# A change to a kernel

A Trainium2 kernel in Tile. Each change is traced through the code before it is run; then its result is given, and at the end why.

## The inputs

From the reference program:

~~~python
D_MODEL = 1024
BATCH = 1
SEQ = 1024
DEPTH = 1
HEAD_DIM = 64
HEADS_PER_GROUP = 4
DILATED_GROUPS = ((128, 1), (512, 4), (2048, 16))
N_ATTN_GROUPS = len(DILATED_GROUPS)
N_ATTN_HEADS = N_ATTN_GROUPS * HEADS_PER_GROUP
ATTN_WIDTH = N_ATTN_HEADS * HEAD_DIM
ATTN_OUT_WIDTH = HEADS_PER_GROUP * HEAD_DIM
BLOCK = 128
N_BUCKETS = 32
MAX_DISTANCE = 2048
NEG_INF = -1e30
SSM_GROUP = 16
SSM_WIDTH = 512
SSM_GROUPS = SSM_WIDTH // SSM_GROUP
SSM_STATE = 64
DT_MIN = 1e-3
DT_MAX = 1e-1
D_FF = 2816
EPS = 1e-6
IN_WIDTH = 3 * ATTN_WIDTH + SSM_WIDTH + 2 * D_MODEL
kernel_name = "hybrid_dilated_attn_s5_macaron"
~~~

The reference program's inputs, by name, type and shape:

~~~text
x: float32 [1, 1024, 1024]
ffn1_norm: float32 [1, 1024]
ffn1_w_gate: float32 [1, 1024, 2816]
ffn1_w_up: float32 [1, 1024, 2816]
ffn1_w_down: float32 [1, 2816, 1024]
mix_norm: float32 [1, 1024]
w_in: float32 [1, 1024, 4864]
gate_bias: float32 [1, 2048]
rel_bias_table: float32 [32, 12]
ssm_a_re: float32 [1, 32, 64]
ssm_a_im: float32 [1, 32, 64]
ssm_log_dt: float32 [1, 32]
ssm_b_re: float32 [1, 32, 64, 16]
ssm_b_im: float32 [1, 32, 64, 16]
ssm_c_re: float32 [1, 32, 16, 64]
ssm_c_im: float32 [1, 32, 16, 64]
ssm_d: float32 [1, 512]
ssm_w_glu: float32 [1, 512, 1024]
w_attn_branch: float32 [1, 256, 1024]
w_ssm_branch: float32 [1, 512, 1024]
w_out: float32 [1, 1024, 1024]
ffn2_norm: float32 [1, 1024]
ffn2_w_gate: float32 [1, 1024, 2816]
ffn2_w_up: float32 [1, 1024, 2816]
ffn2_w_down: float32 [1, 2816, 1024]
final_norm: float32 [1024]
~~~

## The kernel

This version passes the check below. Parts that the changes do not touch are left out, as marked.

~~~python
import math
from contextlib import ExitStack
import numpy as np
import concourse.bass as bass
import concourse.tile as tile
from concourse import mybir
from concourse._compat import with_exitstack
F32 = mybir.dt.float32
F32R = mybir.dt.float32r
I32 = mybir.dt.int32
AF = mybir.ActivationFunctionType
OP = mybir.AluOpType
AX = mybir.AxisListType
S = 1024
D = 1024
KD = 8
NT = 8
FF = 2816
NF = FF // 128
EPS = 1e-6
# ... lines 21 to 28 left out
class _Recorder:
    def __init__(self, engine, ops):
        self._engine, self._ops = engine, ops
    def __getattr__(self, name):
        f = getattr(self._engine, name)
        return lambda *a, **k: self._ops.append(lambda: f(*a, **k))
@with_exitstack
def tile_layer(ctx: ExitStack, tc: tile.TileContext, w, out: bass.AP, taps=None):
    nc = tc.nc
    ctx.enter_context(tc.manual_schedule())
    consts = ctx.enter_context(tc.tile_pool(name="consts", bufs=1))
    sb = ctx.enter_context(tc.tile_pool(name="sb", bufs=1))
    ps = ctx.enter_context(tc.tile_pool(name="ps", bufs=1, space=bass.MemoryType.PSUM))
    dram = ctx.enter_context(tc.tile_pool(name="dram", bufs=1, space=bass.MemoryType.DRAM))
    V, A, G, P = nc.vector, nc.scalar, nc.gpsimd, nc.tensor
    def bank(i):
        return ps.tile([128, 512], F32, name=f"bank{i}", tag=f"bank{i}")
    def slot(name, dt=F32):
        return sb.tile([128, 1024], dt, name=name, tag="g", bufs=41)
    def half_slot(name):
        return sb.tile([128, 512], F32, name=name, tag="h", bufs=15)
    def two(name):
        t = slot(name)
        return t[:, :512], t[:, 512:]
    def dt_(shape, name):
        return dram.tile(list(shape), F32, name=name)
    def split(hi, lo, src, scale=None, e=None):
        if scale is None:
            A.copy(out=hi, in_=src)
            (e or V).tensor_tensor(out=lo, in0=src, in1=hi.bitcast(F32), op=OP.subtract)
        else:
            A.activation(out=hi, in_=src, func=AF.Copy, scale=scale)
            V.scalar_tensor_tensor(lo, src, scale, hi.bitcast(F32), op0=OP.mult, op1=OP.subtract)
    pid = half_slot("pid")[:, :128]
    G.iota(pid, pattern=[[1, 128]], base=0, channel_multiplier=-1, allow_small_or_imprecise_dtypes=True)
    ident = consts.tile([128, 128], F32, name="ident")
    V.tensor_scalar(ident, pid, 0.0, None, op0=OP.is_equal)
    gains = consts.tile([128, 3, KD], F32, name="gains")
    gbias = consts.tile([128, 16], F32, name="gbias")
    loads, makes = [], []
    st = {"load": 0, "pre": 0, "make": 0, "use": 0, "ahead": 4, "rb": 4, "pre_ahead": 2}
    raws, units = {}, {}
    def load_to(n):
        while st["load"] < min(n, len(loads)):
            raws[st["load"]] = loads[st["load"]]()
            st["load"] += 1
    def pump(to):
        to = min(to, len(makes))
        while st["make"] < to:
            while st["pre"] < min(st["make"] + st["pre_ahead"], len(makes)):
                need, pre = makes[st["pre"]][:2]
                load_to(need)
                if pre:
                    pre()
                st["pre"] += 1
            units[st["make"]] = makes[st["make"]][2]()
            st["make"] += 1
            nx = makes[min(st["make"], len(makes) - 1)]
            load_to(nx[0] + min(st["rb"], nx[3]))
    def next_unit(ahead=None):
        n = st["use"]
        st["use"] += 1
        pump(n + 1 + (st["ahead"] if ahead is None else ahead))
        return units.pop(n)
    def pair(name):
        t = slot(name, F32R)
        return t[:, :512], t[:, 512:]
    def plain(dma):
        i = len(loads)
# ... lines 98 to 101 left out
        def make():
            hi, lo = slot("whi", F32R), slot("wlo", F32R)
            split(hi, lo, raws.pop(i), None, G)
            return hi, lo
        loads.append(load)
        makes.append((i + 1, None, make, 9))
    def small(src):
        i = len(loads)
        def load():
            r = half_slot("araw")
            nc.sync.dma_start(out=r, in_=src)
            return r
        def make():
            p = pair("ap")
            split(p[0], p[1], raws.pop(i))
            return p
        loads.append(load)
        makes.append((i + 1, None, make, 9))
# ... lines 120 to 123 left out
    def mm3(pt, lhs, rhs, start, stop, more=False):
        P.matmul(pt, lhsT=lhs[0], rhs=rhs[0], start=start, stop=False, skip_group_check=more)
        P.matmul(pt, lhsT=lhs[0], rhs=rhs[1], start=False, stop=False, skip_group_check=more)
        P.matmul(pt, lhsT=lhs[1], rhs=rhs[0], start=False, stop=stop, skip_group_check=more)
    HALF = (slice(0, 512), slice(512, 1024))
    def proj(pt, u, rhs, off=0, step=128, k0=0, k1=None):
        n = len(rhs)
        for k in range(k0, n if k1 is None else k1):
            kk = slice(off + step * k, off + step * k + 128)
            mm3(pt, (u[0][:, kk], u[1][:, kk]), rhs[k], k == 0, k == n - 1)
# ... lines 134 to 140 stand in the diff
        if dve:
            V.tensor_tensor_reduce(o, x, x, 1.0, 0.0, OP.mult, OP.add, acc)
        else:
            A.activation(out=o, in_=x, func=AF.Square, accum_out=acc)
        if i == 3:
            (V if t > 3 else G).tensor_scalar(acc, acc, 1.0 / D, EPS, op0=OP.mult, op1=OP.add)
# ... lines 147 to 152 stand in the diff
            E.tensor_scalar(m, r, r, z, op0=OP.mult, op1=OP.mult)
            E.tensor_scalar(r, m, 1.5, r, op0=OP.add, op1=OP.mult)
    pend = []
    def settle(left=0):
        while len(pend) > left:
            pend.pop(0)()
    def norm_to(t):
        h, i = divmod(t, 4)
        V.tensor_scalar(XN[t], X[t], SS[h][:, 1, i:i + 1], None, op0=OP.mult)
    def rstd_first(h, i0, i1, E):
        y, r, m, _, z = (SS[h][:, i, i0:i1] for i in range(5))
        E.tensor_scalar(y, y, 1.0 / D, EPS, op0=OP.mult, op1=OP.add)
        E.tensor_scalar(z, y, -0.5, None, op0=OP.mult)
        E.tensor_scalar(r.bitcast(I32), y.bitcast(I32), -0.5, float(0x5F3759DF), op0=OP.mult, op1=OP.add)
        for _ in range(3):
            E.tensor_tensor(out=m, in0=r, in1=r, op=OP.mult)
            E.tensor_tensor(out=m, in0=m, in1=z, op=OP.mult)
            if E is V:
                E.scalar_tensor_tensor(r, m, 1.5, r, op0=OP.add, op1=OP.mult)
            else:
                E.tensor_scalar(m, m, 1.5, None, op0=OP.add)
                E.tensor_tensor(out=r, in0=m, in1=r, op=OP.mult)
    def norm_act(t):
        h, i = divmod(t, 4)
        A.activation(out=XN[t], in_=X[t], func=AF.Copy, scale=SS[h][:, 1, i:i + 1])
    def turned(h, k, b):
        pt = bank(b)
        for i in range(4):
            P.transpose(pt[:, i * 128:(i + 1) * 128], XN[4 * h + i][:, k * 128:(k + 1) * 128], ident)
        return pt
    def h_seven(h, gi, banks, H, pts=None):
        def put(name, k, f, e=None):
            p = pair(name)
# ... lines 186 to 206 stand in the diff
                del XN[i]
            return
        t2 = [slot("t2") for _ in range(2)]
# ... lines 210 to 252 stand in the diff
    def seven(ap, c0):
        c = {}
        def load(d2):
            def f():
                r = slot("wraw").rearrange("p (k c) -> p k c", k=4)
                src = ap[512 * d2:512 * d2 + 512, c0:c0 + 256].rearrange("(k p) c -> p k c", p=128)
                nc.sync.dma_start(out=r, in_=src)
                c[f"a1{d2 + 1}"], c[f"a2{d2 + 1}"] = r[:, :, :128], r[:, :, 128:]
                return None
            return f
        def comb(name, a, b, op, into=None):
            def f():
                o = c[into] if into else half_slot(name).rearrange("p (k c) -> p k c", k=4)
                V.tensor_tensor(out=o, in0=c[a], in1=c[b], op=op)
                c[name] = o
            return f
        pre = {"S2": (comb("S1", "a21", "a22", OP.add), comb("S2", "S1", "a11", OP.subtract)),
               "S3": (comb("S3", "a21", "a11", OP.subtract, "a21"),),
               "S4": (comb("S4", "a12", "S2", OP.subtract, "S2"),)}
        def make(name):
            def f():
                p = pair("wp")
                pv = [x.rearrange("p (k c) -> p k c", k=4) for x in p]
                split(pv[0], pv[1], c[name])
                if name == "S1":
                    del c["S1"]
                return p
            return f
        return load(0), load(1), {n: ((lambda fs=pre[n]: [f() for f in fs]) if n in pre else None, make(n))
                                  for n in SEVEN}
    def seven_units(ms):
        i, us = len(loads), ms[:HEADS]
        for d in range(2):
            loads.extend(m[d] for m in us)
        for x, n in enumerate(FIRST):
            makes.extend((i + (j + 1 if x == 0 else len(us) + j + 1),) + m[2][n] + (min(x, 1) * 0,)
                         for j, m in enumerate(us))
        i = len(loads)
# ... lines 291 to 304 stand in the diff
        for k in range(4):
            kk = slice(128 * k, 128 * k + 128)
            mm3(pt, (a[0][:, kk], a[1][:, kk]), b[k], new and k == 0, k == 3, not new)
            if k == 1:
                yield MID
    class Stores(list):
        def extend(self, items):
            list.extend(self, [(2, o, t, None) for o, t in items])
        def add(self, o, t, then=None):
            self.append((2, o, t, then))
        def step(self):
            new = [(n - 1, *r) for n, *r in self]
            self[:] = [x for x in new if x[0] > 0]
            for n, o, t, then in new:
                if n <= 0:
                    nc.sync.dma_start(out=o, in_=t)
                    if then:
                        then()
# ... lines 323 to 332 stand in the diff
                A.activation(out=s1, in_=pt, func=AF.Copy, scale=scale(m))
            return s1
        def plus(m, o, pt, t):
            if scale(m) is None:
# ... lines 337 to 381 stand in the diff
                emit(m, (0, 0), pa, None)
                yield
            py = bank(b2)
            yield from product(py, next_unit(), H["T1"], True)
            used(m, "T1")
            s2 = half_slot("s2")
            plus(m, s2, py, s1)
            yield
            pz = bank(b1)
            yield from product(pz, next_unit(), H["T3"], True)
            used(m, "T3")
            emit(m, (1, 1), pz, s2)
            yield
            yield from product(py, next_unit(), H["b22"], False)
            used(m, "b22")
            emit(m, (0, 1), py, s1)
            yield
            yield from product(pz, next_unit(), H["T4"], False)
# ... lines 400 to 416 stand in the diff
                    A.activation(out=t, in_=pt, func=AF.Silu)
# ... lines 418 to 436 stand in the diff
                    if o == "S1":
                        ab["S1"], ab["S2"] = two("S12")
                    elif o not in ab:
                        ab[o] = half_slot(o)
                    G.tensor_tensor(out=ab[o], in0=ab[a], in1=ab[b], op=op)
                    store(o)
                return f
            def store(*names):
                late.extend((aD[c, LEFT.index(n)], ab[n]) for n in names)
            store((0, 0), (1, 0), (1, 1))
            slow.extend((tt("S1", (0, 1), (1, 1), OP.add), tt("S2", "S1", (0, 0), OP.subtract),
                         tt((0, 1), (0, 0), (0, 1), OP.subtract), tt("S4", (1, 0), "S2", OP.subtract)))
        def each():
# ... lines 450 to 456 stand in the diff
    LEFT = ((0, 0), (1, 0), "S2", "S1", "S4", (0, 1), (1, 1))
    def down_units(d, n, left):
        ev, od, t1 = {}, {}, {}
        def load(x, c, r):
            def f():
                x[c] = slot("wraw")
                nc.sync.dma_start(out=x[c], in_=d[128 * r:128 * r + 128, :])
            return f
        def tt(o, a, b, op):
            return lambda: G.tensor_tensor(out=o(), in0=a(), in1=b(), op=op)
        def t1_(c):
            def f():
                t1[c] = half_slot("T1")
                G.tensor_tensor(out=t1[c], in0=od[c][:, HALF[1]], in1=ev[c][:, HALF[0]], op=OP.subtract)
            return f
        for m in range(7):
            for c in range(n):
# ... lines 474 to 477 left out
                if m < 2:
                    loads.append(load((ev, od)[m], c, 2 * c + m))
                pre = {1: tt(e(1), o(1), e(1), OP.subtract), 2: tt(e(0), e(1), e(0), OP.add), 3: t1_(c),
                       4: tt(e(0), o(0), e(0), OP.subtract)}.get(m)
                raw = (e(0), o(0), e(0), lambda c=c: t1.pop(c), lambda c=c: od.pop(c)[:, HALF[1]], e(1),
                       lambda c=c: ev.pop(c)[:, HALF[0]])[m]
                def make(raw=raw):
                    p = pair("wp")
                    split(p[0], p[1], raw())
                    return p
                makes.append((len(loads), pre, make, 9))
                left(m, c)
    def down(n, src, scale, before, after, flag=None, tail=4):
        U1, U2, U4 = [{} for _ in range(3)]
        pts, late = {}, min(4, n - 1)
# ... lines 493 to 496 left out
        def onto(t, hh, v):
            V.scalar_tensor_tensor(X[t][:, HALF[hh]], v, scale, X[t][:, HALF[hh]], op0=OP.mult, op1=OP.add)
        def prod(m, side, new, tail, fin, first=None):
            U = {}
            def acc(c, i):
                wu, a = U[c]
                if new and c == 0:
                    pts[side, i] = bank(4 * side + i)
                tt = slice(128 * i, 128 * i + 128)
                mm3(pts[side, i], (a[0][:, tt], a[1][:, tt]), wu, new and c == 0, c == n - 1, not new)
            for c in range(n - tail):
                U[c] = next_unit(), next_unit()
                for i in range(4):
                    acc(c, i)
                del U[c]
                if first:
                    first(c)
                yield
            for i in range(4):
                if first:
                    first(n - tail + i)
                for c in range(n - tail, n):
                    if i == 0:
                        U[c] = next_unit(), next_unit()
                    acc(c, i)
                fin(i, pts[side, i])
                yield
        def keep1(i, pt):
            U1[i], U2[i] = two("U")
            A.copy(out=U1[i], in_=pt)
        def keep(U):
            def f(i, pt):
                if i not in U:
                    U[i], U[i + 1] = two("U")
                V.tensor_tensor(out=U[i], in0=pt, in1=U1[i], op=OP.add)
            return f
# ... lines 533 to 535 left out
        def mix0(c):
            if c < 4:
                onto(c, 0, pts.pop((0, c)))
                before(c, 0)
                onto(c, 1, U1.pop(c))
        def x1(c):
            if c == 0:
                load_x_(1)
            if late <= c < late + 4:
                i = c - late
                onto(4 + i, 1, U4.pop(i))
                onto(4 + i, 0, U2.pop(i))
# ... lines 548 to 556 left out
        yield from prod(0, 0, True, 1, keep1)
        yield from prod(1, 0, False, 1, lambda i, pt: None)
        yield from prod(2, 1, True, 1, keep(U2))
        yield from prod(3, 1, False, 1, keep(U4), x0)
        yield from prod(4, 1, False, 4, end0, mix0)
        if flag is not None:
            flag.append(True)
        yield from prod(5, 0, True, 1, lambda i, pt: onto(4 + i, 1, pt), x1)
        yield from prod(6, 0, False, tail, end1, x1_done)
    def when(flag, gen):
        while not flag:
            yield
        yield from gen
    Ed = dt_((12, 128, 384), "Ed")
    def later(n, gen):
        for _ in range(n):
            yield
        yield from gen
    E1 = dt_((12, 384), "E1")
    def bias_tables():
        for g, d in enumerate(DIL):
            tab = consts.tile([4, NB], F32, name=f"tab{g}")
            A.dma_start(out=tab, in_=w["rel_bias_table"][:, 4 * g:4 * g + 4].rearrange("b h -> h b"),
                        allow_slow_non_contiguous=True)
            e = half_slot("e")[:4, :384]
            G.memset(e, NEG)
            s = 0
            while s <= 128:
                b, s1 = _bucket(s * d), s
                while s1 < 128 and _bucket((s1 + 1) * d) == b:
                    s1 += 1
                V.tensor_copy(out=e[:, 255 - s1:256 - s], in_=tab[:, b:b + 1].to_broadcast([4, s1 - s + 1]))
                s = s1 + 1
            yield
            A.dma_start(out=E1[4 * g:4 * g + 4], in_=e)
            del e
            yield
        for _ in range(3):
            yield
        for h in range(12):
            A.dma_start(out=Ed[h], in_=E1[h:h + 1, :].to_broadcast([128, 384]))
            yield
# ... lines 599 to 619 left out
    def s5_base():
# ... lines 621 to 625 left out
        A.dma_start(out=raw[:, 0], in_=w["ssm_a_re"][0].rearrange("(p a) n -> p (a n)", a=2))
        A.dma_start(out=raw[:, 1], in_=w["ssm_a_im"][0].rearrange("(p a) n -> p (a n)", a=2))
        ld = sb.tile([16, 2], F32, name="ld", tag="ld")
        A.dma_start(out=ld, in_=w["ssm_log_dt"][0].rearrange("(p a) -> p a", a=2))
        A.dma_start(out=DC, in_=w["ssm_d"][0].rearrange("(u p) -> p u", p=128), allow_slow_non_contiguous=True)
# ... lines 631 to 637 left out
        pt = bank(7)
# ... lines 639 to 644 left out
        V = _Recorder(nc.vector, ops)
        ct = half_slot("ct")
        def tt(o, a, b, op):
            V.tensor_tensor(out=o, in0=a, in1=b, op=op)
# ... lines 649 to 682 left out
        k, r, r2, s, c, b1 = z[6], z[7], z[8], z[9], z[10], z[11]
# ... lines 684 to 703 left out
        V.tensor_scalar(c, c, 1.0, None, op0=OP.add)
        V.tensor_copy(out=zi[1], in_=k)
        V.tensor_scalar(zi[2], zi[1], 1, None, op0=OP.bitwise_and)
        V.tensor_copy(out=b1, in_=zi[2])
        V.tensor_scalar(zi[2], zi[1], 2, None, op0=OP.bitwise_and)
        ss, sc = z[12], z[13]
        V.tensor_copy(out=ss, in_=zi[2])
        tt(sc, ss, b1, OP.add)
        V.tensor_scalar(ss, ss, -1.0, 1.0, op0=OP.mult, op1=OP.add)
        V.tensor_scalar(z[14], sc, 1.0, None, op0=OP.is_ge)
        V.tensor_scalar(sc, sc, 3.0, None, op0=OP.is_lt)
# ... lines 715 to 724 left out
        are, aim = PW[:, 0, :, 1], PW[:, 1, :, 1]
# ... lines 726 to 738 left out
        V.reciprocal(out=den, in_=den)
# ... lines 740 to 783 left out
        V.tensor_copy(out=AIS[:, 1], in_=AW[:, 1, :, 0])
        V.tensor_reduce(out=DEL, in_=ident.rearrange("p (g c) -> p c g", c=16), axis=AX.X, op=OP.add)
# ... lines 786 to 806 left out
    def s5_tile(ut):
# ... lines 808 to 815 left out
        U = slot("U").rearrange("p (g x) -> p g x", g=8)
# ... lines 817 to 820 left out
        W, CA = two("W"), slot("CA")
# ... lines 822 to 825 left out
        for o, X_, lo, sg in ((W, BB, 0, 1), (CAv, CT, 1, -1)):
# ... lines 827 to 855 left out
        V.tensor_copy(out=ks[:, 144:256], in_=pk[:, 16:128])
# ... lines 857 to 890 left out
        E = m12[:, 256:384].rearrange("p (i q k) -> p i q k", i=2, q=4)
        V.tensor_copy(out=E[:, :, :, 0:15], in_=Vr[:, :, :, 0:15, T5 - 1])
# ... lines 893 to 901 left out
        t2 = half_slot("t2")[:, :480].rearrange("p (q k m) -> p q k m", q=4, k=15)
# ... lines 903 to 915 left out
        pts = (bank(6), bank(7))
# ... lines 917 to 934 left out
    def s5_all():
        for ut in range(4):
            for _ in s5_tile(ut):
                late5.step()
                yield
        while len(saved) < 22:
            yield
        fetch(0, "vqk")
        late5.flush()
        done["s5"] = 4
# ... lines 945 to 956 left out
    def attention():
        I, SS, PP, EX = {}, {}, {}, {}
        def nk(it, b):
            return 256 if (it % 3 == 0 and b > 0) or (it % 3 == 1 and b % 2) else 128
        def scores(it, b):
# ... lines 962 to 967 left out
            pts = [t[:, 256 * (b % 2):256 * (b % 2) + n] for t in I["pts"]]
# ... lines 969 to 988 left out
        def turn(it, b):
# ... lines 990 to 1086 left out
        V.tensor_tensor(out=nat(M, 4), in0=nat(R[0][:, 0], 4), in1=vw(R[1][:, 0], 4), op=OP.max)
        V.tensor_tensor(out=nat(M, 16), in0=nat(M, 16), in1=vw(R[2][:, 0], 16), op=OP.max)
        for g, d in enumerate(DIL):
            V.tensor_tensor(out=nat(Eg[:, g], d), in0=vw(R[g][:, 0], d), in1=nat(M, d), op=OP.subtract)
        A.activation(out=Eg, in_=Eg, func=AF.Exp)
# ... lines 1092 to 1094 left out
        V.tensor_tensor(out=nat(M, 4), in0=nat(R[0][:, 1], 4), in1=vw(R[1][:, 1], 4), op=OP.add)
        V.tensor_tensor(out=nat(M, 16), in0=nat(M, 16), in1=vw(R[2][:, 1], 16), op=OP.add)
        V.reciprocal(out=M, in_=M)
# ... lines 1098 to 1131 left out
        for _ in range(6):
# ... lines 1133 to 1141 left out
    MATS = [("u", 0), ("u", 1)] + [(n, g) for g in range(3) for n in "qkv"] + [("g", i) for i in range(8)]
    saved = set()
    def mixer_units():
        wi = w["w_in"][0]
        ms = [seven(wi, {"q": 0, "k": 768, "v": 1536, "u": 2304, "g": 2816}[n] + 256 * i) for n, i in MATS]
        seven_units(ms)
    def project(H, second_half, freed):
        tiles, late = {}, Stores()
        def emit(m, blk, pt, t):
# ... lines 1151 to 1192 left out
            def f(r):
                rv = r.rearrange("p (k a c) -> p k a c", k=4, a=2)
                for a in range(2):
                    nc.sync.dma_start(out=rv[:, :, a, :], in_=gl.rearrange("(k p) c -> p k c", p=128)
                                      [:, :, 512 * a + 128 * o:512 * a + 128 * o + 128])
# ... lines 1198 to 1205 left out
    MS = {}
    def tanh_half(o, x):
        A.activation(out=o, in_=x, func=AF.Tanh, scale=0.5)
    def gated(o, pt, t):
        V.scalar_tensor_tensor(o, t, 1.0, pt, op0=OP.add, op1=OP.mult)
# ... lines 1211 to 1266 left out
    def out_operands(wo):
        wr = {}
        def load(k):
            def f():
                wr[k] = slot("wraw")
                nc.sync.dma_start(out=wr[k], in_=wo[128 * k:128 * k + 128, :])
            return f
        def left(k, h):
            def make():
                p = pair("ap")
                split(p[0], p[1], raw_m[k // 2].pop((k % 2, h)))
                return p
            makes.append((len(loads), None, make, 9))
        def right(k, hh):
            def make():
                p = pair("wp")
                split(p[0], p[1], wr[k][:, HALF[hh]])
                if hh:
                    del wr[k]
                return p
            makes.append((len(loads), None, make, 9))
        for k in range(KD):
            loads.append(load(k))
# ... lines 1290 to 1292 left out
        for k in range(KD):
            left(k, 1)
    def out_product(src, before, after, flag):
        W, L, pts = {}, {}, {}
# ... lines 1297 to 1300 left out
        def acc(hh, i, k):
            if k == 0:
                pts[hh, i] = bank(4 * hh + i if flag == [] else i)
            tt = slice(128 * i, 128 * i + 128)
            mm3(pts[hh, i], (L[k][0][:, tt], L[k][1][:, tt]), W[k, hh], k == 0, k == KD - 1)
        def done_(t, hh):
            V.tensor_tensor(out=X[t][:, HALF[hh]], in0=pts.pop((hh, t % 4)), in1=X[t][:, HALF[hh]], op=OP.add)
            (after if hh else before)(t, hh)
        tail = 2
        for k in range(KD):
            if k == 1:
                load_x_(0)
            W[k, 0], W[k, 1], L[k] = next_unit(), next_unit(), next_unit()
            if k < KD - tail:
# ... lines 1315 to 1318 left out
                del L[k]
        for i in range(4):
            for hh in range(2):
                for k in range(KD - tail, KD):
# ... lines 1323 to 1325 left out
        L.clear()
        flag.append(True)
        for hh in range(2):
            tail = 4 if hh else 1
            for k in range(KD):
                if hh == 0:
                    L[k] = next_unit(2)
                    if k == 1:
                        load_x_(1)
                if k < KD - tail:
                    for i in range(4):
                        acc(hh, i, k)
                    del W[k, hh]
                    if hh:
                        del L[k]
                        pump(st["make"] + 1)
                    yield
            for i in range(4):
                for k in range(KD - tail, KD):
                    acc(hh, i, k)
                done_(4 + i, hh)
                if hh:
                    pump(st["make"] + 1)
                if hh or i == 3:
                    yield
            for k in range(KD - tail, KD):
                del W[k, hh]
    def attn_out():
# ... lines 1354 to 1359 left out
        for m in range(8):
            if m % 4 == 0:
                wa = next_unit()
# ... lines 1363 to 1365 left out
            ms, gm = MS.pop(m), ga.pop(m)
            for h in range(2):
                pa = bank((2 * m + h) % 4)
                proj(pa, wa, [tuple(x[:, HALF[h]] for x in oT[i]) for i in range(2)], 128 * (m % 4), 512)
                g = raw_m[m // 2][m % 2, h] = gm[:, HALF[h]]
                gated(g, pa, g)
                G.tensor_tensor(out=g, in0=g, in1=ms[:, HALF[h]], op=OP.add)
            yield
    X1, X2 = dt_((8, 128, 1024), "X1"), dt_((8, 128, 1024), "X2")
    def run(main, *side, often=()):
        side = list(side)
        for x in main:
            for s in list(side):
                if (x != MID or s in often) and next(s, "end") == "end":
                    side.remove(s)
        return side
    pace = [2]
    def fast(gen):
        n = 0
        while True:
            n += pace[0]
            while n >= 8:
                n -= 8
                if next(gen, "end") == "end":
                    return
            yield
    def drain(side):
        while side:
            for s in list(side):
                if next(s, "end") == "end":
                    side.remove(s)
# ... lines 1397 to 1400 left out
        for i in range(4):
            X[4 * h + i] = slot("x")
            nc.sync.dma_start(out=X[4 * h + i], in_=xin[4 * h + i])
    load_x(0)
    nc.sync.dma_start(out=gains[:, 0], in_=w["ffn1_norm"][0].rearrange("(k p) -> p k", p=128),
                      allow_slow_non_contiguous=True)
    ffn_units(1)
# ... lines 1408 to 1415 stand in the diff
        gain_in(1, "mix_norm")
        gain_in(2, "ffn2_norm")
        G.dma_start(out=gbias, in_=w["gate_bias"][0].rearrange("(m p) -> p m", p=128), allow_slow_non_contiguous=True)
        yield
    def sq_first(t, hh):
        squares(t, HALF[hh], 3)
# ... lines 1422 to 1430 stand in the diff
            settle(1)
# ... lines 1432 to 1475 stand in the diff
              when(half0, later(13, h_seven(0, 1, (4, 5, 6, 7), H)))))
    st.update(ahead=2, rb=3)
    pace[0] = 10
    freed = []
    def ssm_first(k):
        while len(freed) < k + 1:
# ... lines 1482 to 1488 stand in the diff
    pace[0] = 16
    side = run(ssm_out(), *side, often=(att,))
    drain(side)
    drain(run(attn_out()))
    oT.clear()
    H = {}
    half0 = []
    st.update(ahead=7, pre_ahead=2)
# ... lines 1497 to 1503 stand in the diff
        squares(t, HALF[hh], 3)
        V.tensor_tensor(out=X[t][:, HALF[hh]], in0=X[t][:, HALF[hh]], in1=fg[:, HALF[hh]], op=OP.mult)
    def to_out(t, hh):
        squares(t, HALF[hh], 0)
        h, i = divmod(t, 4)
        rstd(t, V if t > 3 else G)
        def g():
            r, o = SS[h][:, 1, i:i + 1], out[0, t * 128:(t + 1) * 128]
            A.activation(out=XN[t][:, HALF[1 - hh]], in_=X[t][:, HALF[1 - hh]], func=AF.Copy, scale=r)
            V.scalar_tensor_tensor(XN[t][:, HALF[hh]], X[t][:, HALF[hh]], r, fg[:, HALF[hh]],
                                   op0=OP.mult, op1=OP.mult)
            nc.sync.dma_start(out=o[:, HALF[hh]], in_=XN[t][:, HALF[hh]])
            A.dma_start(out=o[:, HALF[1 - hh]], in_=XN[t][:, HALF[1 - hh]])
        pend.append(g)
        settle(1 if t < 7 else 2)
    drain(run(down(NF // 2, tile_of(X2), 0.5, gain_first, to_out, tail=6)))
# ... lines 1520 to 1524 left out
def kernel(**inputs):
# ... lines 1526 to 1528 left out
    from concourse import mybir as _mybir
    from concourse.bass_utils import run_bass_kernel_spmd as _run
# ... lines 1531 to 1537 left out
    o = nc.dram_tensor("out_0_dram", (1, S, D), _mybir.dt.float32, kind="ExternalOutput").ap()
# ... lines 1539 to 1542 left out
~~~

## The check

Each version is built for the chip and then run in the instruction-level simulator with its race detector on. The run must end, and the outputs must be finite and agree with the reference within bounds. A version can fail by a data race, a semaphore race, a deadlock, NaN or inf, wrong values, a read of memory that it has not written, or a refusal by the build. The simulator fills memory that was never written with NaN and refuses most reads of bytes that still belong to an earlier tile. Tile gives a tile its slot at its first write; tiles of one tag take their slots in the order in which the code first writes them, while other ready work may be reordered; a deadlock over slots is found when the kernel is built.

## Change 1, to the kernel above

~~~diff
--- before.py
+++ after.py
@@ -134,7 +134,7 @@
     X, XN, SS = {}, {}, {}
     def squares(t, cs, i, dve=False):
         if t not in XN:
-            if t % 4 == 0:
+            if not any(u // 4 == t // 4 for u in XN):
                 SS[t // 4] = sb.tile([128, 5, 4], F32, name="ss", tag="ss", bufs=2)
             XN[t] = slot("xn")
         o, x, acc = XN[t][:, cs], X[t][:, cs], SS[t // 4][:, i, t % 4:t % 4 + 1]
@@ -147,6 +147,14 @@
     def rstd(t, E):
         y, r, m, p, z = (SS[t // 4][:, i, t % 4:t % 4 + 1] for i in range(5))
         E.tensor_scalar(y, y, 1.0 / D, p, op0=OP.mult, op1=OP.add)
+        E.tensor_scalar(z, y, -0.5, None, op0=OP.mult)
+        E.tensor_scalar(r.bitcast(I32), y.bitcast(I32), -0.5, float(0x5F3759DF), op0=OP.mult, op1=OP.add)
+        for _ in range(3):
+            E.tensor_scalar(m, r, r, z, op0=OP.mult, op1=OP.mult)
+            E.tensor_scalar(r, m, 1.5, r, op0=OP.add, op1=OP.mult)
+    def rstd_one(t, E):
+        y, r, m, _, z = (SS[t // 4][:, i, t % 4:t % 4 + 1] for i in range(5))
+        E.tensor_scalar(y, y, 1.0 / D, EPS, op0=OP.mult, op1=OP.add)
         E.tensor_scalar(z, y, -0.5, None, op0=OP.mult)
         E.tensor_scalar(r.bitcast(I32), y.bitcast(I32), -0.5, float(0x5F3759DF), op0=OP.mult, op1=OP.add)
         for _ in range(3):
@@ -186,21 +194,42 @@
             split(p[0], p[1], f, None, e)
             H[name][k] = p
         F = H.setdefault("F", {})
-        def first_blocks(k):
-            F["T1", k], F["T4", k] = two("F1")
+        def whole_hi(k, pt):
+            H[("b11", "b21")[k // 4]][k % 4] = p = pair("b")
+            A.activation(out=p[0], in_=pt, func=AF.Copy, scale=gains[:, gi, k:k + 1])
+            return p
+        def whole_lo(k, pt, p):
+            V.scalar_tensor_tensor(p[1], pt, gains[:, gi, k:k + 1], p[0].bitcast(F32), op0=OP.mult, op1=OP.subtract)
+        def whole_raw(k, pt):
+            n = ("T1", "T4")[k // 4]
+            if k % 2 == 0:
+                F[n, k % 4], F[n, k % 4 + 1] = two("F1")
+            A.activation(out=F[n, k % 4], in_=pt, func=AF.Copy, scale=gains[:, gi, k:k + 1])
         if h == 0:
             settle()
             H.update({n: [None] * 4 for n in ("b11", "b21", "b22", "T1", "T2", "T3", "T4")})
-            for k in range(KD):
-                n = ("b11", "b21")[k // 4]
-                pt = pts[k] if pts else turned(h, k, banks[k % len(banks)])
-                H[n][k % 4] = hi, lo = pair(n)
-                A.activation(out=hi, in_=pt, func=AF.Copy, scale=gains[:, gi, k:k + 1])
-                if not pts:
-                    if k < 4:
-                        first_blocks(k)
-                    A.activation(out=F[("T1", "T4")[k // 4], k % 4], in_=pt, func=AF.Copy, scale=gains[:, gi, k:k + 1])
-                V.scalar_tensor_tensor(lo, pt, gains[:, gi, k:k + 1], hi.bitcast(F32), op0=OP.mult, op1=OP.subtract)
+            if pts:
+                for k in range(4):
+                    whole_lo(k, pts[k], whole_hi(k, pts[k]))
+                whole_raw(0, pts[0])
+                whole_raw(1, pts[1])
+                yield
+                whole_raw(2, pts[2])
+                yield
+                whole_raw(3, pts[3])
+                whole_lo(4, pts[4], whole_hi(4, pts[4]))
+                yield
+                for k in (5, 6):
+                    whole_lo(k, pts[k], whole_hi(k, pts[k]))
+                for k in (4, 5, 6):
+                    whole_raw(k, pts[k])
+                del pts[:]
+                yield
+            for k in range(KD) if pts is None else (7,):
+                pt = turned(h, k, banks[k % len(banks)])
+                q = whole_hi(k, pt)
+                whole_raw(k, pt)
+                whole_lo(k, pt, q)
                 if k % 2:
                     yield
             for i in range(4):
@@ -210,43 +239,31 @@
         T2 = [t2[k // 2][:, HALF[k % 2]] for k in range(4)]
         def tt(e, o, a, b, op=OP.subtract):
             e.tensor_tensor(out=o, in0=a, in1=b, op=op)
-        if gi == 0:
-            for k in range(4):
-                first_blocks(k)
-            for n, o in (("b11", "T1"), ("b21", "T4")):
-                for k in range(4):
-                    hi, lo = H[n][k]
-                    tt(G, F[o, k], hi.bitcast(F32), lo.bitcast(F32), OP.add)
-                yield
         settle()
         for k in range(4):
             g1 = gains[:, gi, k:k + 1]
-            F["T3", k], F["b22", k] = two("F2")
+            if k % 2 == 0:
+                for n in ("T3", "b22"):
+                    F[n, k], F[n, k + 1] = two("F2")
             p1, p2 = (turned(h, 4 * j + k, banks[(2 * k + j) % len(banks)]) for j in range(2))
             A.activation(out=F["b22", k], in_=p2, func=AF.Copy, scale=gains[:, gi, 4 + k:5 + k])
             V.scalar_tensor_tensor(F["T1", k], p1, g1, F["T1", k], op0=OP.mult, op1=OP.subtract)
             tt(V, T2[k], F["b22", k], F["T1", k])
-            put("T2", k, T2[k])
-            V.scalar_tensor_tensor(F["T3", k], p1, g1, F["b22", k], op0=OP.mult, op1=OP.subtract)
             if k == 3:
                 for i in range(4, 8):
                     del XN[i]
             yield
+            V.scalar_tensor_tensor(F["T3", k], p1, g1, F["b22", k], op0=OP.mult, op1=OP.subtract)
+            put("T2", k, T2[k])
+            yield
         H["go"] = True
-        yield
-        for k in range(4):
-            put("T1", k, F["T1", k])
-            put("T3", k, F["T3", k])
-            del F["T1", k], F["T3", k]
-            tt(V, F["T4", k], F["T4", k], T2[k])
-        yield
-        del t2, T2
-        for i in range(2):
-            for k in (2 * i, 2 * i + 1):
-                put("b22", k, F["b22", k])
-                put("T4", k, F["T4", k])
-                del F["b22", k], F["T4", k]
-            yield
+        for n in ("T1", "T3", "b22", "T4"):
+            for k in range(4):
+                if n == "T4":
+                    tt(V, F[n, k], F[n, k], T2[k])
+                put(n, k, F[n, k])
+                del F[n, k]
+                yield
     HEADS = 4
     FIRST = ("a11", "a12", "S2")
     SEVEN = ("a11", "S2", "a12", "S1", "S3", "S4", "a22")
@@ -291,14 +308,36 @@
         for j, m in enumerate(us):
             makes.extend((i,) + m[2][n] + (max(0, 2 * j - 2),) for n in SEVEN if n not in FIRST)
         for m in ms[HEADS:]:
-            i = len(loads)
-            loads.extend(m[:2])
-            makes.extend((i + (1 if n == "a11" else 2),) + m[2][n] + (9,) for n in SEVEN)
+            matrix_units(m)
+    def matrix_units(m, names=SEVEN):
+        i = len(loads)
+        loads.extend(m[:2])
+        makes.extend((i + (1 if n == "a11" else 2),) + m[2][n] + (9,) for n in names)
+    EARLY, KEPT = 6, 2
+    def early_units(ms, again, n):
+        def some(us, d):
+            for m in us:
+                loads.append(m[d])
+                makes.append((len(loads),) + m[2][FIRST[d]] + (0,))
+        some(ms[:n], 0)
+        some(ms[:n], 1)
+        for m in ms[n:EARLY]:
+            some([m], 0)
+            some([m], 1)
+        i = len(loads)
+        makes.extend((i,) + m[2]["S2"] + (0,) for m in ms[:KEPT])
+        for m in ms[:KEPT]:
+            makes.extend((i,) + m[2][x] + (9,) for x in SEVEN if x not in FIRST)
+        for m in again:
+            matrix_units(m, [x for x in SEVEN if x not in FIRST[:2]])
+        for m in ms[EARLY:]:
+            matrix_units(m)
+    FFN_TURN = {1: 5, 2: 2}
     aD = dt_((NF // 2, 7, 128, 512), "aD")
     def ffn_units(i):
         g, u, d = (w[f"ffn{i}_w_{n}"][0] for n in ("gate", "up", "down"))
         ms = [seven(x, 256 * c) for c in range(NF // 2) for x in (g, u)]
-        seven_units(ms)
+        early_units(ms, [seven((g, u)[m % 2], 256 * (m // 2)) for m in range(KEPT, EARLY)], FFN_TURN[i])
         down_units(d, NF // 2, lambda n, c: small(aD[c, n]))
     MID = "in the middle of a product"
     def product(pt, a, b, new):
@@ -323,10 +362,15 @@
         def flush(self):
             while self:
                 self.step()
-    def sevens(H, second_half, n, banks, head_banks, spare, emit, each, scale=lambda m: None, freed=None):
-        head = {}
+    def sevens(H, second_half, n, banks, head_banks, spare, emit, each, scale=lambda m: None, freed=None, early=None):
+        head, two_s1 = {}, {}
         def keep(m, pt):
-            s1 = half_slot("s1")
+            if m < (EARLY if early else 0):
+                if m % 2 == 0:
+                    two_s1[m], two_s1[m + 1] = two("s1")
+                s1 = two_s1.pop(m)
+            else:
+                s1 = half_slot("s1")
             if scale(m) is None:
                 A.copy(out=s1, in_=pt)
             else:
@@ -337,45 +381,64 @@
                 V.tensor_tensor(out=o, in0=pt, in1=t, op=OP.add)
             else:
                 V.scalar_tensor_tensor(o, pt, scale(m), t, op0=OP.mult, op1=OP.add)
-        def first(ms):
-            for m in ms:
-                pa = bank(head_banks[m])
-                yield from product(pa, next_unit(), H["b11"], True)
-                head[m] = (pa, keep(m, pa))
+        def stepped(gen):
+            for x in gen:
                 next(second_half, None)
-                yield
-            for m in ms:
-                yield from product(head[m][0], next_unit(), H["b21"], False)
-                next(second_half, None)
-                yield
+                yield x
+            next(second_half, None)
+            yield
+        def head_a(m):
+            pa = bank(head_banks[m])
+            yield from product(pa, next_unit(), H["b11"], True)
+            head[m] = (pa, keep(m, pa))
+        def head_b(m):
+            yield from product(head[m][0], next_unit(), H["b21"], False)
+            if early:
+                pa, s1 = head[m]
+                emit(m, (0, 0), pa, None)
+                head[m] = (None, s1)
+        def head_t(m):
+            px = bank(spare[m])
+            yield from product(px, next_unit(), H["T2"], True)
+            plus(m, head[m][1], px, head[m][1])
+        def first():
+            a = early or HEADS
+            for f in (head_a, head_b):
+                for m in range(a):
+                    yield from stepped(f(m))
+            for m in range(a, EARLY if early else 0):
+                yield from stepped(head_a(m))
+                yield from stepped(head_b(m))
             while "go" not in H:
                 next(second_half)
                 yield
-            for m in ms:
-                px = bank(spare[m])
-                yield from product(px, next_unit(), H["T2"], True)
-                plus(m, head[m][1], px, head[m][1])
-                next(second_half, None)
-                yield
+            for m in range(KEPT if early else HEADS):
+                yield from stepped(head_t(m))
         def used(m, name):
             if freed is not None and m == n - 1:
                 del H[name]
                 freed.append(name)
+        def t2_product(m, b1, s1):
+            px = bank(b1)
+            yield from product(px, next_unit(), H["T2"], True)
+            used(m, "T2")
+            plus(m, s1, px, s1)
         def matrix(m):
             b0, b1, b2 = banks(m)
             if m in head:
                 pa, s1 = head.pop(m)
-                emit(m, (0, 0), pa, None)
+                if pa is not None:
+                    emit(m, (0, 0), pa, None)
+                if early and m >= KEPT:
+                    yield from t2_product(m, b1, s1)
+                    yield
             else:
                 pa = bank(b0)
                 yield from product(pa, next_unit(), H["b11"], True)
                 used(m, "b11")
                 s1 = keep(m, pa)
                 yield
-                px = bank(b1)
-                yield from product(px, next_unit(), H["T2"], True)
-                used(m, "T2")
-                plus(m, s1, px, s1)
+                yield from t2_product(m, b1, s1)
                 yield
                 yield from product(pa, next_unit(), H["b21"], False)
                 used(m, "b21")
@@ -400,17 +463,19 @@
             used(m, "T4")
             emit(m, (1, 0), pz, s1)
             yield
-        yield from first(range(HEADS))
+        yield from first()
         for m in range(n):
             for x in matrix(m):
+                next(second_half, None)
                 if x != MID:
-                    next(second_half, None)
                     each()
                 yield x
-    def gate_up(H, second_half):
+    def gate_up(H, second_half, turn, head_banks, spare):
         SG, late, AB, slow = {}, Stores(), {}, []
         def emit(m, blk, pt, sbf):
             c, up = divmod(m, 2)
+            if (0, 0) == blk and not up:
+                AB[c] = {}
             if not up:
                 t = half_slot("sg")
                 if sbf is None:
@@ -418,19 +483,18 @@
                 else:
                     V.tensor_tensor(out=t, in0=pt, in1=sbf, op=OP.add)
                     A.activation(out=t, in_=t, func=AF.Silu)
-                SG[blk] = t
+                SG[c, blk] = t
             else:
-                t = SG.pop(blk)
+                t = SG.pop((c, blk))
                 if sbf is None:
                     V.tensor_tensor(out=t, in0=pt, in1=t, op=OP.mult)
                 else:
                     u = half_slot("up")
                     V.tensor_tensor(out=u, in0=pt, in1=sbf, op=OP.add)
                     V.tensor_tensor(out=t, in0=u, in1=t, op=OP.mult)
-                AB[blk] = t
+                AB[c][blk] = t
                 if blk == (1, 0):
-                    combine_left(c, dict(AB))
-                    AB.clear()
+                    combine_left(c, AB.pop(c))
         def combine_left(c, ab):
             def tt(o, a, b, op):
                 def f():
@@ -450,7 +514,8 @@
             if slow:
                 slow.pop(0)()
             late.step()
-        yield from sevens(H, second_half, NF, lambda m: (0, 2, 4) if m % 2 == 0 else (1, 3, 5), (0, 1, 6, 7), (4, 2, 3, 5), emit, each)
+        yield from sevens(H, second_half, NF, lambda m: (0, 2, 4) if m % 2 == 0 else (1, 3, 5), head_banks, spare,
+                          emit, each, early=turn)
         while slow:
             slow.pop(0)()
         late.flush()
@@ -1408,8 +1473,9 @@
     mixer_units()
     out_units()
     ffn_units(2)
-    load_to(HEADS)
+    load_to(2)
     load_x(1)
+    load_to(5)
     def gain_in(i, nm):
         G.dma_start(out=gains[:, i], in_=w[nm][0].rearrange("(k p) -> p k", p=128), allow_slow_non_contiguous=True)
     def other_gains():
@@ -1422,9 +1488,9 @@
     def normed(keep, norm=norm_to):
         def f(t, hh):
             squares(t, HALF[hh], 0)
-            rstd(t, V if t > 3 else G)
             nc.sync.dma_start(out=keep[t], in_=X[t])
             def g():
+                rstd(t, V if t > 3 else G)
                 norm(t)
                 del X[t]
             pend.append(g)
@@ -1432,44 +1498,47 @@
         return sq_first, f
     H = {}
     ALL = slice(0, D)
-    pts = [bank(k) for k in range(KD)]
+    pts = [bank(k) for k in range(KD - 1)]
     def turn_first(i):
-        for k in range(KD):
-            P.transpose(pts[k][:, i * 128:(i + 1) * 128], XN[i][:, k * 128:(k + 1) * 128], ident)
+        for k, pt in enumerate(pts):
+            P.transpose(pt[:, i * 128:(i + 1) * 128], XN[i][:, k * 128:(k + 1) * 128], ident)
     squares(0, ALL, 0)
-    rstd_first(0, 0, 1, V)
+    rstd_one(0, V)
     norm_to(0)
     turn_first(0)
     squares(1, ALL, 0)
-    rstd_first(0, 1, 2, G)
+    rstd_one(1, G)
     for t in (2, 3):
         squares(t, ALL, 0)
     norm_act(1)
     turn_first(1)
-    rstd_first(0, 2, 4, V)
-    norm_to(2)
-    norm_act(3)
+    for t in (2, 3):
+        rstd_one(t, V)
+        norm_to(t)
+        turn_first(t)
     for i in range(4):
         del X[i]
-    turn_first(2)
-    turn_first(3)
     pump(1)
-    for i, _ in enumerate(h_seven(0, 0, None, H, pts)):
-        if i in (1, 3):
-            pump(1 + (i + 1) // 2)
+    start = h_seven(0, 0, (4,), H, pts)
+    next(start)
+    pump(3)
+    for t in (6, 7, 4, 5):
+        squares(t, ALL, 0, t < 6)
+    next(start)
+    pump(4)
+    next(start)
+    rstd_first(1, 0, 4, V)
+    next(start)
     del pts
     def late_half():
-        for t in range(4, 8):
-            squares(t, ALL, 0, t & 1)
-        rstd_first(1, 0, 4, V)
-        yield
+        yield
+        yield from start
         for t in range(4, 8):
             (norm_to, norm_act)[t % 2](t)
             del X[t]
-        for _ in range(1):
-            yield
-        yield from h_seven(1, 0, (2, 3, 4, 5), H)
-    drain(run(gate_up(H, late_half()), later(30, other_gains()), later(40, bias_tables()), later(60, s5_base())))
+        yield
+        yield from later(6, h_seven(1, 0, (4, 5, 6, 7), H))
+    drain(run(gate_up(H, late_half(), FFN_TURN[1], (7, 0, 1, 2, 3, 0), (1, 2)), later(30, other_gains()), later(40, bias_tables()), later(60, s5_base())))
     H = {}
     half0 = []
     drain(run(down(NF // 2, tile_of(xin), 0.5, *normed(X1), half0),
@@ -1482,7 +1551,7 @@
             yield
         yield from ssm_in(k)
     att = fast(att_all())
-    side = run(project(H, later(0, h_seven(1, 1, (1, 2, 6, 7), H)), freed), s5_all(),
+    side = run(project(H, later(5, h_seven(1, 1, (1, 2, 6, 7), H)), freed), s5_all(),
                att, att_sum(0), att_sum(1),
                *(ssm_first(k) for k in range(4)),
                often=(att,))
@@ -1497,7 +1566,7 @@
     drain(run(out_product(tile_of(X1), *normed(X2, norm_act), half0),
               when(half0, later(9, h_seven(0, 2, (4, 5, 6, 7), H)))))
     st.update(ahead=4, rb=4, pre_ahead=2)
-    drain(run(gate_up(H, later(1, h_seven(1, 2, (2, 3, 4, 5), H)))))
+    drain(run(gate_up(H, later(6, h_seven(1, 2, (2, 3, 4, 5), H)), FFN_TURN[2], (6, 7, 0, 1, 6, 7), (0, 1))))
     fg = slot("fgain")
     A.dma_start(out=fg, in_=w["final_norm"][None, :].to_broadcast([128, D]))
     def gain_first(t, hh):
~~~

### Trace

1. Hunks in order.
 - `squares`: new test for allocating `SS`, tag `ss`.
 - `rstd_one` is added, using EPS as an immediate.
 - `h_seven`: `whole_hi`, `whole_lo` and `whole_raw`, a staged path over seven banks, and finer yields. Tag `g` tiles `b`, `F1`, `F2`.
 - `matrix_units` and `early_units`: new order of loads and units. EARLY 6, KEPT 2.
 - `sevens`: `keep` puts early `s1` in tag `g`; heads become `head_a`, `head_b`, `head_t`; `second_half` advances at MID too.
 - `gate_up`: `AB` and `SG` are keyed by chunk; new head banks.
 - Prelude: `load_to(2)`, `load_to(5)`, seven `pts`, squares in order 6, 7, 4, 5.
 - `normed`: `rstd` moves into `g`.
 - The `later` counts change.

2. Does squaring t=6 first leave `SS[1]` unset? `if not any(u // 4 == t // 4 for u in XN)` sees only XN 0 to 3, so 6 allocates it, and 7, 4, 5 find XN[6]. All four columns of row 0 are then written before `rstd_first(1, 0, 4, V)`. Later halves start with their XN deleted, so one tile is made per half.

3. Is `rstd_one` initialised? It reads row 0, written by `squares(t, ALL, 0)`; row 3 is never read, because EPS is the immediate. The `tensor_scalar(m, r, r, z)` form already stands in `rstd` and is used there on G. In `normed`, `g` runs `rstd` and then `norm`; `settle()` opens both halves of `h_seven`, before any transpose of XN. Nothing is read early.

4. Unit order against consumers, FFN1 (n=5).
 - Makes: a11 of m0–4 (0–4), a12 of m0–4 (5–9), m5 a11 and a12 (10, 11), S2 of m0 and m1 (12, 13), S1, S3, S4, a22 of m0 (14–17), the same of m1 (18–21), then S2, S1, S3, S4, a22 of each reloaded matrix.
 - `first` takes head_a 0–4, head_b 0–4, both for 5, then head_t 0 and 1. `matrix(0)` takes S1, S3, S4, a22. `if early and m >= KEPT` takes S2 first for m=2–5. From m=6 the full SEVEN order matches.
 - FFN2 with n=2 alternates a11 and a12 for 2–5, as does the second loop of `first`.
 - The reloads use `(g, u)[m % 2]` and `m // 2`, the same columns. S2 needs a21, a22, a11; the need is i+2, so both halves are loaded.

5. Is every entry of H filled before its product?
 - `stepped` makes two nexts per product. Next 1 yields. Next 2 runs k=7 and sets b21[3], while head_b(0) begins after 10. Next 3 deletes XN 0–3 and normalises 4–7. Nexts 4–9 are `later`. Nexts 10–17 run k=0–3, with T2[3] at 17. T1 comes at 18–21, T3 at 22–25, b22 at 26–29, T4 at 30–33.
 - Heads use 24 nexts, head_t 28. T1's product starts after 28, T3's after 30, b22's after 32, T4's after 34. All are filled.
 - FFN2, `later(6)`: T4[3] at 30. Mixer, `later(5)`, four heads: T2[3] at 13, T4[3] at 29, while its product starts after 24+6=30.

6. PSUM banks, FFN1. `pts` holds 0–6 and head_a(0) takes 7. k=7 takes bank 4 again after `whole_raw(4)`. Heads 1–4 take 0–3, after the last reads of those `pts`. Half 1 uses 4–7; bank 7 is first taken at next 12, after head_b(0) ended and `emit(m, (0, 0), pa, None)` read it. Head 5 takes bank 0 after head_b(1) emitted. Spares 1 and 2 are free by then. FFN2 has heads in 6, 7, 0, 1 and half 1 in 2–5, which are disjoint. For the mixer, `project`'s banks and most of `s5_tile` are left out, so the new meeting of its banks 6 and 7 cannot be traced.

7. `gate_up`: is chunk state mixed? `(0, 0)` of an even m makes `AB[c]`; early heads reach m=0, 1, …, 5 in order, so `SG.pop((c, blk))` always follows its writer. `AB.pop(c)` at `(1, 0)` holds four blocks. The keys do not collide.

8. Does tag `g` (41) run dry in FFN1? Loads leave their views in `c` for ever in the unchanged `seven`, and 22 matrices of two loads each exceed 41 slots, so a slot must come back after the last access rather than when Python drops the name. Removing `del t2, T2` therefore keeps nothing.
 - At the pump for n=9: H 13 (b11, b21, T2, one T1), F 8, t2 2, units 5, raws 8 (m0 and m1 four, reloads four), s1 3. Total 39.
 - At n=12's MID: H 19, F 5, t2 2, units 5, raws 7, s1 3 make 41, and T3[3] asks for a 42nd. Is that a cycle? Product 12 needs only its unit and T2, so PE finishes it and frees unit 12 without the waiting copy. It is a wait, not a loop.
 - At n=13 and n=14 the new units likewise wait for products 13 and 14, whose operands exist. b22[3] at next 29 can take unit 15's slot: its product needs T3 only.

9. The tightest place is T4[3] at next 33, since product 17 needs it and units 17–20 cannot be freed before it. H 27, F 1, t2 1, units 17–20 four (16 is freed by its own product), raws 5, s1 3: 41. But `tt(V, F[n, k], F[n, k], T2[k])` precedes `put` and is the last access of the second t2 slot. That returns one, and T4[3] fits as the 41st. In FFN2 the same put falls at next 30, with 41 held; product 15 needs only T3 and frees a unit. No cycle closes on this count, though the margin in FFN1 is nil.

10. Tag `h` (15): early `s1` moved to `g`, S1 and S2 are held for two matrices instead of four, and three early (0, 0) blocks are added. At the start 4+3 replaces 8+4. The later peak mixes stores and S5 tiles partly left out, so no total can be formed.

11. Python details: `for k in range(KD) if pts is None else (7,)` takes `(7,)`, since `del pts[:]` leaves an empty list. `turned` for k=7 still finds XN 0–3, deleted only at next 3. F1 pairs are made at even k, and 4, 5, 6 run before 7, so `F["T4", 3]` exists.

12. Order, names and banks close in the printed lines. The riskiest new access is the first write of T4[3]'s pair with the pool full, closed by the `tt` before its `put`. The remaining doubt is a slot deadlock from a tile missed in that count, or the mixer's hidden banks. A pass is the likelier result.

Verdict before the run: it passes the check (chance of passing: 66 in 100).

### Result

The version passed the check. It also gave the right result on a Trainium2 chip.

## Why change 1 passed

A near version deadlocked:

~~~text
DeadlockException: Deadlock detected!
Tile bank2_691 (needed by I-696, InstMatmult from kernel.py::125) is waiting for a slot of tag 'bank2' (without tag= or offset=, a tile's tag is its name) of pool 'ps' (bufs=1); all of that tag's slots are held by bank2_642.
[cut]
~~~

From that version to this one:

~~~diff
--- before.py
+++ after.py
@@ -202,7 +202,8 @@
             V.scalar_tensor_tensor(p[1], pt, gains[:, gi, k:k + 1], p[0].bitcast(F32), op0=OP.mult, op1=OP.subtract)
         def whole_raw(k, pt):
-            if k < 4:
-                F["T1", k], F["T4", k] = two("F1")
-            A.activation(out=F[("T1", "T4")[k // 4], k % 4], in_=pt, func=AF.Copy, scale=gains[:, gi, k:k + 1])
+            n = ("T1", "T4")[k // 4]
+            if k % 2 == 0:
+                F[n, k % 4], F[n, k % 4 + 1] = two("F1")
+            A.activation(out=F[n, k % 4], in_=pt, func=AF.Copy, scale=gains[:, gi, k:k + 1])
         if h == 0:
             settle()
@@ -242,5 +243,7 @@
         for k in range(4):
             g1 = gains[:, gi, k:k + 1]
-            F["T3", k], F["b22", k] = two("F2")
+            if k % 2 == 0:
+                for n in ("T3", "b22"):
+                    F[n, k], F[n, k + 1] = two("F2")
             p1, p2 = (turned(h, 4 * j + k, banks[(2 * k + j) % len(banks)]) for j in range(2))
             A.activation(out=F["b22", k], in_=p2, func=AF.Copy, scale=gains[:, gi, 4 + k:5 + k])
~~~

The code decides it. A tile of tag `g` (`bufs=41`) returns only after the last access to either half.

The tight place is the FFN1 write of `T3[3]`. There `H` holds 19 pairs, `t2` 2, units 12 to 16 five, raw loads 7 and `s1` 3, which is 36. Now `F` adds 5: both T1 tiles and the first T3 tile are back, because `F[n, k % 4], F[n, k % 4 + 1] = two("F1")` and the T3/b22 loop pair neighbours of one name, which die together. That makes 41, and product 12 frees the slot needed.

The near version paired `F["T1", k], F["T4", k]` and `F["T3", k], F["b22", k]`. All eight stay until b22 and T4 are put, so 44 slots would be held, three more than the 41, and with `T3[3]`'s own slot four must return. Products 12, 13 and 14 can return three. Product 15 takes `pz = bank(b1)`, bank 2, which `head_t(1)` used before. Its reader, `plus`, stands behind the stalled put. Product 15 also reads `T3[3]` itself.

That fits the message: bank2_691 waits on bank2_642. Likely these are product 15's and `head_t(1)`'s banks; the message names neither, nor tag `g`, and its tail is cut.

The trace in hindsight. Steps 8 and 9, the count of tag `g`, decided it. The totals 39, 41 and 41 recount correctly.

Step 8, "Product 12 needs only its unit and T2", is false: it also needs bank 1, which head 2 had already released. Step 8, "its product needs T3 only", is false: product 15 in FFN1 also needs its unit and bank 2, which waits on `plus` of `head_t(1)`. Step 9's "product 15 needs only T3" is false too, for it omits its unit and bank 2; in FFN2, though, bank 2 last held a transpose of half 1 (`h_seven(1, 2, (2, 3, 4, 5), H)`), whose readers come before that put, and not `head_t(1)`, which takes bank 1 there. The near version hung on a bank 2, so the trace closed its slot risk without the bank in the chain.

The pass settles the doubts left open in steps 6 and 10 over `project`'s and `s5_tile`'s banks and tag `h`, which rested on left-out lines.

To carry over. When two values share one pool tile, check that their last reads fall together, and recount the pool at its fullest write. For each product expected to free a slot, include its PSUM bank and that bank's pending reader.
